# A change to a kernel

A Trainium2 kernel in Tile. Each change is traced through the code before it is run; then its result is given, and at the end why.

## The inputs

From the reference program:

~~~python
D_MODEL = 1024
BATCH = 1
SEQ = 256
DEPTH = 1
CHUNK = 64
MIX_WIDTH = D_MODEL
CONV_A_WIDTH = D_MODEL // 4
CONV_A_K = 3
CONV_B_WIDTH = D_MODEL // 4
CONV_B_K = 31
SB_HEAD_DIM = 64
SB_HEADS = (MIX_WIDTH - CONV_A_WIDTH - CONV_B_WIDTH) // SB_HEAD_DIM
SB_WIDTH = SB_HEADS * SB_HEAD_DIM
SB_BLOCK = 128
D_FF = 4 * D_MODEL
IN_COLS = 3 * CONV_A_WIDTH + 2 * CONV_B_WIDTH + 3 * SB_WIDTH
RMS_EPS = 1e-6
LN_EPS = 1e-5
DEPTH_2 = 2
N_A_LAYERS = DEPTH_2 // 2
N_B_LAYERS = DEPTH_2 - N_A_LAYERS
RET_HEADS = 4
RET_QK_DIM = D_MODEL // RET_HEADS
RET_V_DIM = 2 * RET_QK_DIM
RET_CHUNK = 128
DIFF_HEAD_DIM = 64
DIFF_HEADS = D_MODEL // (2 * DIFF_HEAD_DIM)
Q_BLOCK = 128
D_FF_2 = ((8 * D_MODEL // 3 + 127) // 128) * 128
CONV_WIDTH = 3
ROPE_BASE = 10000.0
EPS = 1e-6
_drawn_inputs = setup_inputs
def setup_inputs(seed=0):
    out = dict(first_inputs(seed))
    for name, value in second_inputs(seed + 1).items():
        if name != "x":
            out[name + "_2"] = value
    return out
def setup_inputs(seed=0):
    import zlib
    import numpy as np
    out = dict(_drawn_inputs(seed))
    spreads = {}
    factors = {'ln_b_b': 3.476,
     'a_norm_post_2': 2.74,
     'kv_norm_2': 3.876,
     'b_norm_pre_2': 5.746,
     'b_norm_post_2': 16.257,
     'b_subln_2': 14.965,
     'ffn_norm_post_2': 3.316}
    for name, (base, spread) in spreads.items():
        noise = np.random.default_rng([zlib.crc32(name.encode()), seed]).standard_normal(out[name].shape)
        drawn = base * np.exp(spread * noise) if base else spread * noise
        out[name] = __import__('jax').numpy.asarray(drawn.astype(out[name].dtype))
    for name, factor in factors.items():
        out[name] = (out[name] * factor).astype(out[name].dtype)
    return out
~~~

## The kernel

This version passes the check below. Parts that the changes do not touch are left out, as marked.

~~~python
import heapq
import math
from contextlib import ExitStack
import concourse.bass as bass
import concourse.tile as tile
from concourse import mybir
from concourse._compat import with_exitstack
from concourse.masks import make_identity
F32 = mybir.dt.float32
F32R = mybir.dt.float32r
BF16 = mybir.dt.bfloat16
AF = mybir.ActivationFunctionType
ALU = mybir.AluOpType
AX = mybir.AxisListType
PSUM = bass.MemoryType.PSUM
P = 128
S = 256
D = 1024
KD = D // P
EPS = 1e-6
LN_EPS = 1e-5
FF = 4 * D
FF2 = 2816
NF = FF // P
NF2 = FF2 // P
RH = 4
DH = 8
LAG = 5
TAIL = 7
RING = 8
RAWS = 3
KEEP = 5
WARM = 32
HALVED = 6
HELD_CHUNKS = 2
URGENT = 8
BIGS = 5
LAM_INIT = 0.8 - 0.6 * math.exp(-0.3)
GAINS = ["g_ffn", "g_final", "a_norm_pre_2", "a_norm_post_2", "ffn_norm_pre_2:0",
# ... lines 40 to 45 left out
GA0 = SUB0 + 1
NCH = GA0 + KD
SBW = 384
COS0, SIN0, DEC0, ONE0, TRI0 = 0, 256, 512, 2048, 2048 + 2 * SBW
NCONST = TRI0 + 2 * P
V_AFTER = 1
MIX_KT = [4, 5, 6, 7, 0, 2, 3, 1]
def lagged(n, first):
    d = 0
    for i in range(first, n + LAG):
        if i < n:
            yield "up", i
        while d <= i - LAG:
            yield "down", d
            d += 1
def plan():
    u = []
    def ws(w, c):
        u.append(("ws", w, c))
    def xs(w, c):
        for j in range(4):
            u.append(("xs", w, c, j))
    def kt(w, i):
        u.append(("kt", w, i))
# ... lines 70 to 116 left out
    def __init__(self):
        self.fired = False
        self.waiters = []
class Op:
    def __init__(self, flow, prio, cost, lag, calls):
        self.prio, self.cost, self.lag, self.calls = prio, cost, lag, calls
        self.end = Ev()
        self.done = Ev()
class Flow:
    def __init__(self):
        self.now = 0.0
        self.seq = 0
        self.heap = []
        self.free = {}
        self.queue = {}
    def at(self, t, kind, fn):
        self.seq += 1
        heapq.heappush(self.heap, (t, kind, self.seq, fn))
    def fire(self, ev):
        ev.fired = True
        for w in ev.waiters:
            self.at(self.now, 0, w)
        ev.waiters = []
    def spawn(self, gen):
        done = Ev()
        def step():
            while True:
                try:
                    ev = next(gen)
                except StopIteration:
                    self.fire(done)
                    return
                if isinstance(ev, Op):
                    ev = ev.done
                if not ev.fired:
                    ev.waiters.append(step)
                    return
        self.at(self.now, 0, step)
        return done
    def op(self, engine, prio, cost, calls, lag=160.0):
        o = Op(self, prio, cost, lag, calls)
        self.seq += 1
        heapq.heappush(self.queue.setdefault(engine, []), (prio, self.seq, o))
        self.at(max(self.now, self.free.get(engine, 0.0)), 1, lambda: self.kick(engine))
        return o
    def kick(self, engine):
        q = self.queue[engine]
        if not q or self.free.get(engine, 0.0) > self.now:
            return
        _, _, o = heapq.heappop(q)
        for fn, a, k in o.calls:
            fn(*a, **k)
        end = self.now + o.cost
        self.free[engine] = end
        self.at(end, 0, lambda: self.fire(o.end))
        self.at(end + o.lag, 0, lambda: self.fire(o.done))
        self.at(end, 1, lambda: self.kick(engine))
    def run(self):
        while self.heap:
            self.now, _, _, fn = heapq.heappop(self.heap)
            fn()
class Slots:
    def __init__(self, flow, n, make):
        self.flow, self.left, self.make = flow, n, make
        self.waiting = []
    def get(self, n=1):
        if self.waiting or self.left < n:
            ev = Ev()
            self.waiting.append((n, ev))
            yield ev
        else:
            self.left -= n
        got = [self.make() for _ in range(n)]
        return got[0] if n == 1 else got
    def put(self, n=1):
        self.left += n
        while self.waiting and self.waiting[0][0] <= self.left:
            k, ev = self.waiting.pop(0)
            self.left -= k
            self.flow.fire(ev)
CHAIN, ATT, EVAC, SPLIT, IDLE, MAIN = range(6)
class Acts:
    def __init__(self, both):
        self.both = both
        self.hi, self.lo = both[:, 0], both[:, 1]
        self.reset()
    def reset(self):
        self.ready = [[Ev(), Ev()], [Ev(), Ev()]]
        self.hi_in = [[Ev(), Ev()], [Ev(), Ev()]]
def size(ap):
    n = 1
    for s in ap.shape[1:]:
        n *= s
    return n
@with_exitstack
def chain_kernel(ctx: ExitStack, tc: tile.TileContext, x_in, wpack, gains, chan, small_rows, consts, out):
    nc = tc.nc
    flow = Flow()
    units = plan()
    counter = [0]
    def nm(base):
        counter[0] += 1
        return f"{base}_{counter[0]}"
    cpool = ctx.enter_context(tc.tile_pool(name="cpool", bufs=1))
    rawp = ctx.enter_context(tc.tile_pool(name="rawp", bufs=RAWS))
    ringp = ctx.enter_context(tc.tile_pool(name="ringp", bufs=RING))
    bigp = ctx.enter_context(tc.tile_pool(name="bigp", bufs=BIGS))
    tinyp = ctx.enter_context(tc.tile_pool(name="tinyp", bufs=24))
    bankp = ctx.enter_context(tc.tile_pool(name="bankp", bufs=8, space=PSUM))
    def slots(pool, n, shape, dt, tag):
        def make():
            return pool.tile(shape, dt, tag=tag, name=nm(tag), bufs=n)
        return Slots(flow, n, make)
    banks = slots(bankp, 8, [P, 512], F32, "bank")
    big = slots(bigp, BIGS, [P, D], F32, "big")
    raw = slots(rawp, RAWS, [P, 2 * D], F32, "raw")
    def make_unit():
        hi = ringp.tile([P, D], F32R, tag="hi", name=nm("hi"))
        lo = ringp.tile([P, D], F32R, tag="lo", name=nm("lo"))
        return hi, lo
    ring = Slots(flow, RING, make_unit)
    def tiny(n):
        return tinyp.tile([P, 4], F32, tag="tiny", name=nm("tiny"))[:, :n]
    def tt(p, out, a, b, op):
        return flow.op("dve", p, size(out) / 0.96 + 68, [(nc.vector.tensor_tensor, (out, a, b), {"op": op})])
    def stt(p, out, a, s, b, op0, op1):
        return flow.op("dve", p, size(out) / 0.96 + 129,
                       [(nc.vector.scalar_tensor_tensor, (out, a, s, b), {"op0": op0, "op1": op1})])
    def ts(p, out, a, s1, s2, op0, op1=None):
        kw = {"op0": op0}
        cost = size(out) / (0.96 if a.space == PSUM else 1.92) + 68 + 61 * sum(not isinstance(v, (float, type(None))) for v in (s1, s2))
        if op1 is not None:
            kw["op1"] = op1
        return flow.op("dve", p, cost, [(nc.vector.tensor_scalar, (out, a, s1, s2), kw)])
    def act(p, out, a, func, **kw):
        extra = 51 if a.space == PSUM else 94
        extra += 93 * sum(k in kw and not isinstance(kw[k], float) for k in ("scale", "bias", "accum_out"))
        return flow.op("act", p, size(out) / 1.2 + extra, [(nc.scalar.activation, (out, a, func), kw)])
    def pool(p, cost, fn, *a, **kw):
        return flow.op("pool", p, cost, [(fn, a, kw)])
    def load(dst, src, nbytes, more=0.0):
        return flow.op("dma", 0, nbytes / 340.0 + 60 + more, [(nc.sync.dma_start, (dst, src), {})], lag=2000.0)
    def mm(dst, lhsT, rhs, start, stop):
        return (nc.tensor.matmul, (dst,), {"lhsT": lhsT, "rhs": rhs, "start": start, "stop": stop})
    def pe(p, cost, calls):
        return flow.op("pe", p, cost, calls, lag=210.0)
    def tp(p, pairs):
        return pe(p, 96 * len(pairs) + 90, [(nc.tensor.transpose, (dst, src, ident), {}) for dst, src in pairs])
    def split_to(p, hi, lo, src):
        yield act(p, hi, src, AF.Copy)
        yield tt(p, lo, src, hi.bitcast(F32), ALU.subtract)
    def halves(ap):
        return [ap[:, 0:512], ap[:, 512:1024]]
    x_t = [cpool.tile([P, D], F32, tag=f"x{t}", name=f"x{t}") for t in range(2)]
    def load_x(t):
        return [load(x_t[t][:, c:c + 512], x_in[t * P:(t + 1) * P, c:c + 512], P * 512 * 4) for c in (0, 512)]
    x_ready = [load_x(0), None]
    def load_gain(i):
        g = yield from big.get()
        o = load(g, gains[i].partition_broadcast(P), P * D * 4)
        return g, o
    raw_at = {}
    unit_at = {}
    unit_hi = [Ev() for _ in units]
    unit_done = [Ev() for _ in units]
    state = {"pos": 0, "hold": None, "fine": False, "begun": False}
    def load_half(t, pair, c, more=0.0):
        cs = slice(c * D, (c + 1) * D)
        return load(t[:, cs], wpack[pair][:, cs], P * D * 4, more)
    def loader():
        for pair in range(1, len(units) // 2):
            t = yield from raw.get()
            if pair < HALVED:
                ops = [load_half(t, pair, c) for c in range(2)]
            else:
                ops = [load(t, wpack[pair], P * 2 * D * 4)] * 2
            raw_at[pair] = (t, ops, [2])
            flow.fire(pair_seen[pair])
            yield ops[1].end
    pair_seen = [Ev() for _ in range(len(units) // 2)]
    def split_one(i, src, left):
        hi, lo = unit_at[i]
        while state["hold"] is not None and i >= state["pos"] + KEEP:
            yield state["hold"]
        n = HELD_CHUNKS if state["hold"] is not None or state["fine"] else 1
        w = D // n
        for c in range(n):
            o = act(SPLIT, hi[:, c * w:c * w + w], src[:, c * w:c * w + w], AF.Copy)
        yield o
        flow.fire(unit_hi[i])
        for c in range(n):
            cs = slice(c * w, c * w + w)
            o = tt(SPLIT, lo[:, cs], src[:, cs], hi[:, cs].bitcast(F32), ALU.subtract)
        yield o
        left[0] -= 1
        if not left[0]:
            raw.put()
        flow.fire(unit_done[i])
    def splitter():
        for i in range(len(units)):
            unit_at[i] = yield from ring.get()
            yield pair_seen[i // 2]
            t, ops, left = raw_at[i // 2]
            yield ops[i % 2]
            flow.spawn(split_one(i, t[:, (i % 2) * D:(i % 2 + 1) * D], left))
    def take(kind, w):
        i = state["pos"]
        state["pos"] = i + 1
        assert units[i][0] == kind and units[i][1] == w, (i, units[i], kind, w)
        yield unit_hi[i]
        return unit_at.pop(i) + (unit_done[i],)
    def release(slot, op, n=1):
        def body():
            yield op
            slot.put(n)
        flow.spawn(body())
    ident = cpool.tile([P, P], F32, tag="ident", name="ident")
    make_identity(nc, ident)
    mhalf = cpool.tile([P, 4], F32, tag="mhalf", name="mhalf")
    nc.gpsimd.memset(mhalf, -0.5)
    ch = cpool.tile([P, GA0], F32, tag="ch", name="ch")
    sx = Acts(cpool.tile([P, 2, KD, S], F32R, tag="xhl", name="xhl"))
    junk = cpool.tile([P, 512], BF16, tag="junk", name="junk")
    warm = cpool.tile([P, 512], F32R, tag="warm", name="warm")
    nc.gpsimd.memset(warm.bitcast(F32), 0.0)
    def warm_up():
        b = yield from banks.get()
        for _ in range(WARM):
            if state["begun"]:
                break
            o = pe(IDLE, 1180 if flow.now == 0.0 else 430 if flow.now < 6100.0 else 230, [mm(b, warm[:, 0:P], warm, True, True)])
            yield o.end
        yield o
        banks.put()
    def rstd_of(p, v, width=1):
        r = tiny(width)
        yield pool(p, 470, nc.gpsimd.tensor_tensor, r, v, mhalf[:, :width], op=ALU.pow)
        return r
    def square(p, ss, i, src):
        return act(p, junk, src, AF.Square, scale=1.0 / 32.0, accum_out=ss[:, i:i + 1])
    def rstd_halves(p, srcs, ready):
        ss = tiny(2)
        ops = []
        for i in range(2):
            yield ready[i]
            ops.append(square(p, ss, i, srcs[i]))
        for o in ops:
            yield o
        v = tiny(1)
        yield ts(p, v, ss[:, 0:1], ss[:, 1:2], EPS, ALU.add, ALU.add)
        return (yield from rstd_of(p, v))
    def to_channels(p, t, half, xs, dst):
        pt = yield from banks.get()
        yield tp(p, [(pt[:, j * P:(j + 1) * P], xs[:, half * 512 + j * P:half * 512 + (j + 1) * P]) for j in range(4)])
        ksl = slice(half * 4, half * 4 + 4)
        tsl = slice(t * P, (t + 1) * P)
        p3 = pt.rearrange("p (k c) -> p k c", k=4)
        yield act(p, dst.hi[:, ksl, tsl], p3, AF.Copy)
        flow.fire(dst.hi_in[t][half])
        yield tt(p, dst.lo[:, ksl, tsl], p3, dst.hi[:, ksl, tsl].bitcast(F32), ALU.subtract)
        banks.put()
        flow.fire(dst.ready[t][half])
    def prenorm(t, xs, dests, ready):
        p = CHAIN + 0.1 * t
        r = yield from rstd_halves(p, halves(x_t[t]), ready)
        waits = []
        for n, ((g, gop), dst) in enumerate(dests):
            if not isinstance(g, list):
                g = halves(g)
            yield gop
            if n:
                for w in waits:
                    yield w
                waits = []
            for half in range(2):
                cs = slice(half * 512, half * 512 + 512)
                yield stt(p, xs[:, cs], x_t[t][:, cs], r, g[half], ALU.mult, ALU.mult)
                waits.append(flow.spawn(to_channels(p, t, half, xs, dst)))
            p = EVAC + 0.1 * t
        for w in waits:
            yield w
    def residual_add(t, acc, ready):
        ops = []
        for x, a, o in zip(halves(x_t[t]), acc, ready):
            yield o
            ops.append(tt(CHAIN + 0.1 * t, x, x, a, ALU.add))
        release(banks, ops[1], 2)
        return ops
    def residual_post(t, acc, ready, g, hg):
        p = CHAIN + 0.1 * t
        g, gop = g
        yield gop
        ss = tiny(2)
        xs, hs, gs = halves(x_t[t]), halves(hg), halves(g)
        yield ready[0]
        s0 = square(p, ss, 0, acc[0])
        def times_gain():
            yield s0
            yield tt(p, hs[0], acc[0], gs[0], ALU.mult)
# ... lines 416 to 429 left out
    def join(p, out, d):
        yield act(p, out, d[:, S:], AF.Copy)
        yield tt(p, out, d[:, :S], out, ALU.add)
    def wstat(dst, w, sx):
        hi, lo, whole = yield from take("ws", w)
# ... lines 435 to 438 left out
        for half in range(2):
# ... lines 440 to 442 left out
            if merged:
                for two in (ks[:2], ks[2:]):
                    o = pe(MAIN, 458, [mm(dst.rearrange("p (a c) -> p a c", a=2), h3[:, k, :], sx.both[:, :, k, :], k == 0, False) for k in two])
                    yield o.end
                for two in (ks[:2], ks[2:]):
                    o = pe(MAIN, 240, [mm(dst[:, S:], l3[:, k, :], sx.hi[:, k, :], False, k == KD - 1) for k in two])
                    yield o.end
            else:
                for k in ks:
                    o = pe(MAIN, 360, [
                        mm(dst, h3[:, k, :], sx.hi[:, k, :], k == 0, False),
                        mm(dst, h3[:, k, :], sx.lo[:, k, :], False, False),
                        mm(dst, l3[:, k, :], sx.hi[:, k, :], False, k == KD - 1)])
                    yield o.end
        release(ring, o)
        return o
    def xstat_mm(dst, u, j, t, sx):
        hi, lo, whole = u
        tsl = slice(t * P, (t + 1) * P)
        ks = [(2 * j + kk, slice(kk * 512, kk * 512 + 512)) for kk in range(2)]
        parts = (sx.hi_in[t][j // 2], sx.hi, hi), (whole, sx.hi, lo), (sx.ready[t][j // 2], sx.lo, hi)
        for n, (ev, a, b) in enumerate(parts):
            yield ev
            state["begun"] = True
            o = pe(MAIN, 454, [mm(dst, a[:, k, tsl], b[:, cs], n == 0 and k == 0, n == 2 and k == KD - 1) for k, cs in ks])
            yield o.end
        return o
    def xstat_tokens(w, sx, evacs):
        us = []
        for t in range(2):
            for c, evac in enumerate(evacs):
                d = yield from banks.get()
                for j in range(4):
                    if t == 0:
                        us.append((yield from take("xs", w)))
                    o = yield from xstat_mm(d, us[4 * c + j], j, t, sx)
                    if t == 1:
                        release(ring, o)
                flow.spawn(evac(t, d, o))
    def xstat(w, sx, evac):
        dst = yield from banks.get(2)
        ops = [None, None]
        for j in range(4):
            u = yield from take("xs", w)
            for t in range(2):
                ops[t] = yield from xstat_mm(dst[t], u, j, t, sx)
            release(ring, ops[1])
        for t in range(2):
            flow.spawn(evac(t, dst[t], ops[t]))
    def down_mm(acc, n, i, t, u, y, parts=(0, 1)):
        (hi, lo, whole), (yh, yl) = u, y
        yield whole
        tsl = slice(t * P, (t + 1) * P)
        first, last = i == 0, i == n - 1
# ... lines 497 to 504 left out
    class Down:
        def __init__(self, w, n, chain, sx, tail=TAIL):
            self.w, self.n, self.i, self.chain, self.sx = w, n, 0, chain, sx
            self.late_done = Ev()
            self.tail = tail
            self.late = []
            self.acc = None
# ... lines 512 to 540 left out
        def by_parts(self):
            ready = [Ev(), Ev()]
            flow.spawn(self.chain(1, self.acc[1], ready))
            for part in range(2):
                for i, u, y, free in self.late:
                    o = yield from down_mm(self.acc, self.n, i, 1, u, y, (part,))
                flow.spawn(self.tell(o[0], ready[part]))
            flow.fire(self.late_done)
        def tell(self, o, ev):
            yield o
            flow.fire(ev)
        def held(self, o, ev):
            yield o[0]
            state["hold"] = ev
            if self.sx is None:
                yield self.late_done
            else:
                for e in self.sx.ready[0]:
                    yield e
            state["hold"] = None
            flow.fire(ev)
        def then(self, ev, chain):
            yield ev
            yield from chain
        def let(self, o, free):
            release(ring, o[1])
            if free is not None:
                release(free, o[1])
    def simple_evac(fn):
        return fn
    def mix_phase(mp):
        t = yield from raw.get()
        ops = [load_half(t, 0, 0, 1700.0)]
        gch = mp.tile([P, KD], F32, tag="gch", name="gch")
        gop = load(gch, chan[:, GA0:GA0 + KD], P * KD * 4)
        ops.append(load_half(t, 0, 1))
        x_ready[1] = load_x(1)
        raw_at[0] = (t, ops, [2])
        flow.fire(pair_seen[0])
        flow.spawn(warm_up())
        flow.spawn(loader())
        flow.spawn(splitter())
        def first_half(p, t, half, xs):
            pt = yield from banks.get()
            yield tp(p, [(pt[:, j * P:(j + 1) * P], xs[:, half * 512 + j * P:half * 512 + (j + 1) * P]) for j in range(4)])
            yield gop
            ksl = slice(half * 4, half * 4 + 4)
            tsl = slice(t * P, (t + 1) * P)
            p3 = pt.rearrange("p (k c) -> p k c", k=4)
            g3 = gch[:, ksl].rearrange("p (k c) -> p k c", c=1)
            yield tt(SPLIT + 0.5 if half > t else p, p3, p3, g3.broadcast_to([P, 4, P]), ALU.mult)
            yield act(p, sx.hi[:, ksl, tsl], p3, AF.Copy)
            flow.fire(sx.hi_in[t][half])
            yield tt(SPLIT + 0.5 if half > t else p, sx.lo[:, ksl, tsl], p3, sx.hi[:, ksl, tsl].bitcast(F32), ALU.subtract)
            banks.put()
            flow.fire(sx.ready[t][half])
        def first(t, xs):
            p = CHAIN + 0.1 * t
            r = yield from rstd_halves(p, halves(x_t[t]), x_ready[t])
            waits = []
            for half in range(2):
                cs = slice(half * 512, half * 512 + 512)
                yield ts(p, xs[:, cs], x_t[t][:, cs], r, None, ALU.mult)
                waits.append(flow.spawn(first_half(p, t, half, xs)))
            for w in waits:
                yield w
            big.put()
        for t in range(2):
            xs = yield from big.get()
            flow.spawn(first(t, xs))
        one = mp.tile([P, 2 * SBW], F32, tag="one", name="one")
        tri = mp.tile([P, P], F32, tag="tri", name="stri")
        def late_loads():
            yield raw_seen2
            cop = load(ch, chan[:, 0:GA0], P * GA0 * 4)
            oop = load(one, consts[:, ONE0:ONE0 + 2 * SBW], P * 2 * SBW * 4)
            top = load(tri, consts[:, TRI0 + P:TRI0 + 2 * P], P * P * 4)
            yield cop
            yield oop
            yield top
            act(EVAC, identb, ident, AF.Copy)
            yield act(EVAC, trib, tri, AF.Copy)
        raw_seen2 = pair_seen[3]
        consts_in = flow.spawn(late_loads())
        betas = [mp.tile([P, 2, SBW], F32, tag=f"beta{n}", name=f"beta{n}") for n in range(2)]
        free_betas = list(betas)
        gam = mp.tile([P, 2, SBW], F32, tag="gam", name="gam")
        run = mp.tile([P, 2, SBW], F32, tag="run", name="run")
# ... lines 629 to 631 left out
        trib = mp.tile([P, P], BF16, tag="trib", name="trib")
        identb = mp.tile([P, P], BF16, tag="identb", name="identb")
        vp = mp.tile([P, 2, 4, 192], F32, tag="vp", name="vp")
        nc.gpsimd.memset(vp.rearrange("p t i (j c) -> p t i j c", j=3)[:, :, :, 1, :], 0.0)
        v_ready = [Ev(), Ev()]
        def v_evac(t, d, o):
            yield o
            src = d.rearrange("p (i j c) -> p i j c", i=4, j=2)
            yield act(EVAC, vp[:, t].rearrange("p i (j c) -> p i j c", j=3)[:, :, 0:3:2, :], src, AF.Copy)
            banks.put()
            flow.fire(v_ready[t])
        yh = mp.tile([P, KD, S], F32R, tag="yh", name="yh")
        yl = mp.tile([P, KD, S], F32R, tag="yl", name="yl")
        y_ready = [Ev() for _ in range(KD)]
        gpad = mp.tile([P, 2, S + 30], F32, tag="gpad", name="gpad")
        nc.gpsimd.memset(gpad[:, :, 0:30], 0.0)
        sgs = slots(mp, 2, [P, S], F32, "sg")
        glus = [Ev(), Ev()]
        def glu(t, d, o):
            yield o
            sg = yield from sgs.get()
            yield act(EVAC, sg, d[:, S:], AF.Sigmoid)
            yield tt(EVAC, sg, d[:, :S], sg, ALU.mult)
            banks.put()
            pt = yield from banks.get()
            yield tp(EVAC, [(pt[:, c * P:(c + 1) * P], sg[:, c * P:(c + 1) * P]) for c in range(2)])
            sgs.put()
            yield act(EVAC, gpad[:, :, 30 + t * P:30 + (t + 1) * P], pt[:, :S].rearrange("p (c s) -> p c s", c=2), AF.Copy)
            banks.put()
            flow.fire(glus[t])
        yield from xstat_tokens("w_in", sx, [glu])
        cb = mp.tile([P, 2, S], F32, tag="cb", name="cb")
        xn = gpad[:, :, 0:S]
        def conv_b():
            for g in glus:
                yield g
            yield consts_in
            o = None
            for j in range(31):
                for c in range(2):
                    if o is not None:
                        yield o.end
                    w = ch[:, CB0 + 31 * c + j:CB0 + 31 * c + j + 1]
                    if j == 0:
                        o = ts(IDLE, cb[:, c, :], gpad[:, c, j:j + S], w, ch[:, BB0 + c:BB0 + c + 1], ALU.mult, ALU.add)
                    else:
                        o = stt(IDLE, cb[:, c, :], gpad[:, c, j:j + S], w, cb[:, c, :], ALU.mult, ALU.add)
            yield o
            subs = []
            def norm(t):
                pt = yield from banks.get()
                yield tp(ATT, [(pt[:, c * P:(c + 1) * P], cb[:, c, t * P:(t + 1) * P]) for c in range(2)])
                st6 = mp.tile([P, 6], F32, tag=f"st6{t}", name=nm("st6"))
                yield flow.op("dve", ATT, 340, [(nc.vector.bn_stats, (), {"out": st6, "in_": pt[:, :S]})])
                mv = mp.tile([P, 2], F32, tag=f"mv{t}", name=nm("mv"))
                yield flow.op("dve", ATT, 80, [(nc.vector.bn_aggr, (), {"out": mv, "in_": st6})])
                v = tiny(1)
                yield ts(ATT, v, mv[:, 1:2], LN_EPS, None, ALU.add)
                r = yield from rstd_of(ATT, v)
                yield ts(ATT, xn[:, t, :], pt[:, :S], mv[:, 0:1], r, ALU.subtract, ALU.mult)
                banks.put()
            def swish(c):
                pt = yield from banks.get()
                yield tp(ATT, [(pt[:, t * P:(t + 1) * P], xn[:, t, c * P:(c + 1) * P]) for t in range(2)])
                sg = yield from sgs.get()
                g, b = ch[:, LG0 + c:LG0 + c + 1], ch[:, LB0 + c:LB0 + c + 1]
                o = act(ATT, sg, pt[:, :S], AF.Sigmoid, scale=g, bias=b)
                z = cb[:, c, :]
                yield ts(ATT, z, pt[:, :S], g, b, ALU.mult, ALU.add)
                yield o
                banks.put()
                yield tt(ATT, z, z, sg, ALU.mult)
                sgs.put()
                yield from split_to(ATT, yh[:, 2 + c, :], yl[:, 2 + c, :], z)
                flow.fire(y_ready[2 + c])
            for f in [flow.spawn(norm(t)) for t in range(2)]:
                yield f
            for c in range(2):
                subs.append(flow.spawn(swish(c)))
# ... lines 711 to 713 left out
        def sb_av(i, j, at, yp, beta, v_ok):
            cs = slice(j * 64, j * 64 + P)
            yield tp(ATT, [(at[:, b * P:(b + 1) * P], beta[:, j, c0:c0 + P]) for b, c0 in enumerate((0, P, 2 * P))])
            ah = yield from ahs.get()
            yield act(ATT, ah, at[:, 0:384], AF.Copy)
            yield v_ready[0]
            yield v_ready[1]
            if j == 1:
                yield v_ok
            yield pe(ATT, 650, [mm(yp[:, 0:S], vp[:, 0, i, cs], ah[:, 0:S], j == 0, False),
                                mm(yp[:, P:S], vp[:, 1, i, cs], ah[:, S:384], False, j == 1)])
            ahs.put()
        def stick(i, pr):
# ... lines 727 to 757 left out
            bgr.put()
            yield tt(ATT, bf[:, 0:2 * SBW - 1], bf[:, 0:2 * SBW - 1], rf[:, 1:2 * SBW], ALU.mult)
            brun.put()
            at0, at1, yp = yield from banks.get(3)
# ... lines 762 to 764 left out
            yield av1
            free_betas.append(beta)
            bbeta.put()
            yield from split_to(ATT, yh[:, 4 + i, :], yl[:, 4 + i, :], yp[:, :S])
            banks.put(3)
            flow.fire(y_ready[4 + i])
        def qk_evac(pp, o, dst):
            yield o
            yield act(EVAC, dst, pp[:, :S], AF.Copy)
            banks.put()
        for i in range(4):
            pr = []
            for what in range(2):
                pp = yield from banks.get()
                o = yield from wstat(pp[:, :S], "w_in", sx)
                d = yield from qks.get()
                pr.append((d, flow.spawn(qk_evac(pp, o, d))))
            flow.spawn(stick(i, pr))
            if i == V_AFTER:
                yield from xstat("w_in", sx, v_evac)
        def conv_a(c, banks3, o1, o2, o3):
            pc, ph, pb = banks3
            yield o1
            ac = mp.tile([P, S], F32, tag=f"ac{c}", name=nm("ac"))
            yield act(EVAC, ac, pc[:, :S], AF.Copy)
            banks.put()
            up = mp.tile([P, S + 2], F32, tag=f"up{c}", name=nm("up"))
            nc.gpsimd.memset(up[:, 0:2], 0.0)
            yield o2
            yield tt(EVAC, up[:, 2:], ph[:, :S], ac, ALU.mult)
            banks.put()
            yield consts_in
            ca = ac
            yield ts(EVAC, ca, up[:, 2:], ch[:, CA0 + 3 * c + 2:CA0 + 3 * c + 3], None, ALU.mult)
            for j in (1, 0):
                yield stt(EVAC, ca, up[:, j:j + S], ch[:, CA0 + 3 * c + j:CA0 + 3 * c + j + 1], ca, ALU.mult, ALU.add)
            yield o3
            yield tt(EVAC, ca, pb[:, :S], ca, ALU.mult)
            banks.put()
            yield from split_to(EVAC, yh[:, c, :], yl[:, c, :], ca)
            flow.fire(y_ready[c])
        for c in range(2):
            trio, ops = [], []
            evs = [Ev() for _ in range(3)]
            pc = yield from banks.get()
            o1 = yield from wstat(pc[:, :S], "w_in", sx)
            ph = yield from banks.get()
            o2 = yield from wstat(ph[:, :S], "w_in", sx)
            pb = yield from banks.get()
            o3 = yield from wstat(pb[:, :S], "w_in", sx)
            flow.spawn(conv_a(c, (pc, ph, pb), o1, o2, o3))
        g_ffn = yield from load_gain(G_FFN)
        def chain(t, acc, o):
            xs = yield from big.get()
            ops = yield from residual_add(t, acc, o)
            yield from prenorm(t, xs, [(g_ffn, sx)], ops)
            big.put(2 if t == 1 else 1)
# ... lines 822 to 824 left out
    def chain_post(t, acc, o, g_post, dests):
        xs = yield from big.get()
        ops = yield from residual_post(t, acc, o, g_post, xs)
        yield from prenorm(t, xs, dests, ops)
        big.put(1 + (1 + len(dests) if t == 1 else 0))
    def ff_phase(fp):
# ... lines 831 to 836 left out
        f8 = [fp.tile([P, 8, S], F32R, tag=f"f8{c}", name=f"f8{c}") for c in "hl"]
        nat = fp.tile([P, 2, D], F32, tag="nat", name="nat")
# ... lines 839 to 842 left out
            def nat_evac(t, d, o):
                yield o
                n = nat[:, t, cs]
                yield act(EVAC, n, d, AF.Relu)
                banks.put()
                yield tt(EVAC, n, n, n, ALU.mult)
                pt = yield from banks.get()
                yield tp(EVAC, [(pt[:, j * P:(j + 1) * P], n[:, j * P:(j + 1) * P]) for j in range(4)])
                tsl = slice(t * P, (t + 1) * P)
                yield from split_to(EVAC, f8[0][:, ks, tsl], f8[1][:, ks, tsl], pt.rearrange("p (k c) -> p k c", k=4))
                banks.put()
                flow.fire(r8[c][t])
# ... lines 855 to 858 left out
        def evac(pp, o, y):
            yield o
            rl = yield from rls.get()
            yield from join(EVAC, rl, pp)
            banks.put()
            yield stt(EVAC, rl, rl, 0.0, rl, ALU.max, ALU.mult)
            yield from split_to(EVAC, y[0], y[1], rl)
            rls.put()
# ... lines 867 to 869 left out
        def chain(t, acc, o):
            xs = yield from big.get()
            ops = yield from residual_add(t, acc, o)
            r = yield from rstd_halves(CHAIN + 0.1 * t, halves(x_t[t]), ops)
            g, gop = g_final
            yield gop
            ops = [stt(CHAIN + 0.1 * t, xh_, xh_, r, g_, ALU.mult, ALU.mult) for xh_, g_ in zip(halves(x_t[t]), halves(g))]
            yield from prenorm(t, xs, [(a_pre, sx)], ops)
            big.put(3 if t == 1 else 1)
# ... lines 879 to 887 left out
    def preload(func):
        return act(IDLE, junk[:, 0:1], mhalf[:, 0:1], func)
    def both_of(evs):
        for e in evs:
            yield e
    def ret_phase(rp):
        cosb = rp.tile([P, 1, S], F32, tag="cos", name="cosb")
        sinb = rp.tile([P, 1, S], F32, tag="sin", name="sinb")
# ... lines 896 to 898 left out
        oh = rp.tile([P, 16, S], F32R, tag="oh", name="oh")
        ol = rp.tile([P, 16, S], F32R, tag="ol", name="ol")
        o_ready = [[Ev(), Ev()] for _ in range(RH)]
        vs = Slots(flow, 1, lambda: [rp.tile([P, 2, 512], F32R, tag=f"v{c}", name=nm("v")) for c in "hl"])
        qs = [Slots(flow, 1, lambda w=w: rp.tile([P, 2, S], F32, tag=f"q{w}", name=nm("q"))) for w in range(2)]
        rots = Slots(flow, 1, lambda: [rp.tile([P, 2, S], F32, tag=f"rot{c}", name=nm("rot")) for c in "csq"])
        pds = Slots(flow, 1, lambda: [rp.tile([P, 384], d, tag=f"pd{c}", name=nm("pd")) for c, d in (("f", F32), ("h", F32R), ("l", F32R))])
# ... lines 906 to 923 left out
        def scores(h, q, k, qr, kr, out_ev, dec, dop):
# ... lines 925 to 942 left out
            out_ev.append(pd)
        def values(h, t, pd, v, sg, sg_done, other):
            pdh, pdl = pd[1], pd[2]
            od = yield from banks.get()
# ... lines 947 to 972 left out
        def tail(h, pd_ev, pd_box, v, v_in, sg_box, sg_ev):
            yield pd_ev
            for e in v_in:
                yield e
            for t in range(2):
                yield sg_ev[t]
                flow.spawn(values(h, t, pd_box[0], v, sg_box[t], sg_ev[t], None))
# ... lines 980 to 987 left out
            def v_evac(t, d, o, v=v, v_in=v_in):
                yield o
                yield from split_to(EVAC, v[0][:, t, :], v[1][:, t, :], d)
                banks.put()
                flow.fire(v_in[t])
# ... lines 993 to 995 left out
            def g_evac(t, d, o, sg_box=sg_box, sg_ev=sg_ev):
                yield o
                sg_box[t] = yield from sgs.get()
                yield act(EVAC, sg_box[t], d, AF.Silu)
                banks.put()
                flow.fire(sg_ev[t])
# ... lines 1002 to 1021 left out
    def conv_phase(layer, fp, gain_ids, chain_of):
# ... lines 1023 to 1026 left out
        cvs = Slots(flow, 3, lambda: [fp.tile([P, S], F32, tag=f"cv{c}", name=nm("cv"), bufs=3) for c in range(2)])
        sums = Slots(flow, 2, lambda: [fp.tile([P, S], F32, tag=f"sum{c}", name=nm("sum"), bufs=2) for c in range(2)])
        nat = fp.tile([P, 2, D], F32, tag="nat", name="nat")
        n_ready = [[Ev(), Ev()], [Ev(), Ev()]]
        def conv(p, ps, cv, gu, i):
            c0 = FC0 + (layer * 44 + gu * NF2 + i) * 4
            yield act(p, cv, ps, AF.Identity, scale=ch[:, c0 + 2:c0 + 3], bias=ch[:, c0 + 3:c0 + 4])
            for j in (1, 0):
                sh = 2 - j
                yield stt(p, cv[:, sh:], ps[:, 0:S - sh], ch[:, c0 + j:c0 + j + 1], cv[:, sh:], ALU.mult, ALU.add)
# ... lines 1037 to 1067 left out
        def nat_evac_of(c):
            def nat_evac(t, d, o):
                yield o
                yield act(EVAC, nat[:, t, c * 512:(c + 1) * 512], d, AF.Copy)
                banks.put()
                flow.fire(n_ready[c][t])
            return nat_evac
# ... lines 1075 to 1080 left out
        def early(i, y):
            pp = yield from banks.get()
            yield from gate(pp, None, None, i, y, i)
# ... lines 1084 to 1095 left out
    def diff_phase(dp, sb):
        rowt = dp.tile([P, 256], F32, tag="rowt", name="rowt")
        tri = dp.tile([P, 1, P], F32, tag="tri", name="tri")
        r_op = load(rowt, small_rows.partition_broadcast(P), P * 256 * 4)
        t_op = load(tri[:, 0, :], consts[:, TRI0:TRI0 + P], P * P * 4)
        nlam = dp.tile([P, 1], F32, tag="nlam", name="nlam")
        subg = dp.tile([P, 1], F32, tag="subg", name="subg")
        def lam():
            yield r_op
            lv = rowt[:, 0:256].rearrange("p (a b c) -> p a b c", a=2, b=2)
            lprod = dp.tile([P, 2, 64], F32, tag="lprod", name="lprod")
            yield tt(EVAC, lprod, lv[:, :, 0, :], lv[:, :, 1, :], ALU.mult)
            lsum = dp.tile([P, 2], F32, tag="lsum", name="lsum")
            yield flow.op("dve", EVAC, 200, [(nc.vector.tensor_reduce, (lsum, lprod), {"axis": AX.X, "op": ALU.add})])
            lexp = dp.tile([P, 2], F32, tag="lexp", name="lexp")
            yield act(EVAC, lexp, lsum, AF.Exp)
            yield stt(EVAC, nlam, lexp[:, 1:2], LAM_INIT, lexp[:, 0:1], ALU.subtract, ALU.subtract)
            yield ts(EVAC, subg, ch[:, SUB0:SUB0 + 1], 1.0 - LAM_INIT, None, ALU.mult)
        yh = dp.tile([P, KD, S], F32R, tag="yh", name="dyh")
        yl = dp.tile([P, KD, S], F32R, tag="yl", name="dyl")
        qks = [Slots(flow, 2, lambda w=w: dp.tile([P, S], F32, tag=f"q{w}", name=nm("q"), bufs=2))
# ... lines 1117 to 1120 left out
        def evac(pp, o, d, p, merged):
            yield o
            if merged:
                yield from join(p, d, pp)
            else:
                yield act(p, d, pp[:, :S], AF.Copy)
            banks.put()
# ... lines 1128 to 1212 left out
        v = dp.tile([P, 2, D], F32, tag="v", name="dv")
        v_in = [Ev() for _ in range(4)]
        def v_evac_of(c):
            def v_evac(t, d, o):
                yield o
                yield act(EVAC, v[:, t, c * 512:c * 512 + 512], d, AF.Copy)
                banks.put()
                flow.fire(v_in[2 * c + t])
            return v_evac
# ... lines 1222 to 1235 left out
        def coarse():
            yield heads[-1]
            state["fine"] = False
# ... lines 1239 to 1243 left out
    def last_chain(t, acc, o, g):
        hg = yield from big.get()
        ops = yield from residual_post(t, acc, o, g, hg)
        for half in range(2):
            yield ops[half]
            cs = slice(half * 512, half * 512 + 512)
            load(out[t * P:(t + 1) * P, cs], x_t[t][:, cs], P * 512 * 4)
        big.put()
    def main():
        with tc.tile_pool(name="mixp", bufs=1, reuse_waits="tile") as mp:
            yield from mix_phase(mp)
        with tc.tile_pool(name="ffp", bufs=1, reuse_waits="tile") as fp:
            yield from ff_phase(fp)
        with tc.tile_pool(name="retp", bufs=1, reuse_waits="tile") as rp:
            yield from ret_phase(rp)
        with tc.tile_pool(name="bresp", bufs=1, reuse_waits="tile") as bp:
            sb = Acts(bp.tile([P, 2, KD, S], F32R, tag="bhl", name="bhl"))
            with tc.tile_pool(name="cf0p", bufs=1, reuse_waits="tile") as fp:
                yield from conv_phase(0, fp, (F0_POST, KV_G, B_PRE), lambda f_post, kv_g, b_pre: (
                    lambda t, acc, o: chain_post(t, acc, o, f_post, [(kv_g, sx), (b_pre, sb)])))
            with tc.tile_pool(name="difp", bufs=1, reuse_waits="tile") as dp:
                yield from diff_phase(dp, sb)
        with tc.tile_pool(name="cf1p", bufs=1, reuse_waits="tile") as fp:
            yield from conv_phase(1, fp, (F1_POST,), lambda g: (lambda t, acc, o: last_chain(t, acc, o, g)))
    flow.spawn(main())
    with tc.manual_schedule():
        flow.run()
    assert state["pos"] == len(units), (state, units[state["pos"] - 1], len(units), flow.now, banks.left, banks.waiting, big.left, ring.left, raw.left)
def _weight(inputs, name):
    import numpy as np
    base, _, idx = name.partition(":")
    a = np.asarray(inputs[base])
    return a[int(idx or 0)] if a.ndim == 3 else a
# ... lines 1277 to 1293 left out
    def put(at, a, per):
        a = np.asarray(a).reshape(per, -1, P)
        n = a.shape[1]
        c[:, at:at + n * per] = a.transpose(2, 1, 0).reshape(P, n * per)
# ... lines 1298 to 1320 left out
        diag = np.where(i >= j, np.exp(lg * np.maximum(i - j, 0.0)), 0.0) / 16.0
# ... lines 1322 to 1330 left out
def kernel(**inputs):
# ... lines 1332 to 1347 left out
    args = [nc.dram_tensor(n, a.shape, F32, kind="ExternalInput").ap() for n, a in arrays.items()]
    res = nc.dram_tensor("out_0_dram", (S, D), F32, kind="ExternalOutput").ap()
# ... lines 1350 to 1354 left out
~~~

## The check

Each version is built for the chip and then run in the instruction-level simulator with its race detector on. The run must end, and the outputs must be finite and agree with the reference within bounds. A version can fail by a data race, a semaphore race, a deadlock, NaN or inf, wrong values, a read of memory that it has not written, or a refusal by the build. The simulator fills memory that was never written with NaN and refuses most reads of bytes that still belong to an earlier tile. Tile gives a tile its slot at its first write; tiles of one tag take their slots in the order in which the code first writes them, while other ready work may be reordered; a deadlock over slots is found when the kernel is built. The race detector takes semaphore waits and drains, with what follows from them, as order. Queue order serves between TensorE's matmuls and transposes, except in the row-tile case below; on another engine it does not order a compute instruction's write after an earlier compute instruction's read, whatever the distance. It also counts as data races, when nothing orders them, two engines on one PSUM bank and 32-partition quadrant, reads included; two matmuls from different row tiles of one tiling mode into one bank and quadrant; and two Pool instructions in which different Q7 cores both read or both write the same 16 partitions, the cores being counted from each operand's start partition. A wait on an engine's compute instruction covers its earlier compute instructions. Most reads of SBUF or PSUM bytes last written under another tensor's name are refused, padding included.

## Change 1, to the kernel above

~~~diff
--- before.py
+++ after.py
@@ -133,6 +133,8 @@
         self.seq += 1
         heapq.heappush(self.heap, (t, kind, self.seq, fn))
     def fire(self, ev):
+        if ev.fired:
+            return
         ev.fired = True
         for w in ev.waiters:
             self.at(self.now, 0, w)
@@ -270,7 +272,17 @@
     x_t = [cpool.tile([P, D], F32, tag=f"x{t}", name=f"x{t}") for t in range(2)]
     def load_x(t):
         return [load(x_t[t][:, c:c + 512], x_in[t * P:(t + 1) * P, c:c + 512], P * 512 * 4) for c in (0, 512)]
-    x_ready = [load_x(0), None]
+    def side_load(dst, src, nbytes):
+        return flow.op("dma2", 0, nbytes / 340.0 + 400, [(nc.scalar.dma_start, (dst, src), {})], lag=2000.0)
+    def load_first_x():
+        src = x_in[0:P, :]
+        a = load(x_t[0][:, 0:512], src[:, 0:512], P * 512 * 4)
+        g = side_load(gch, chan[:, GA0:GA0 + KD], P * KD * 4)
+        b = side_load(x_t[0][:, 512:], src[:, 512:], P * 512 * 4)
+        return [a, b], g
+    gch = cpool.tile([P, KD], F32, tag="gch", name="gch")
+    x_first, gop = load_first_x()
+    x_ready = [x_first, None]
     def load_gain(i):
         g = yield from big.get()
         o = load(g, gains[i].partition_broadcast(P), P * D * 4)
@@ -312,13 +324,29 @@
         if not left[0]:
             raw.put()
         flow.fire(unit_done[i])
+    def split_first(src, left, ops):
+        hi, lo = unit_at[0]
+        cols = [slice(0, 512), slice(512, D)]
+        for cs, landed in zip(cols, ops):
+            yield landed
+            yield act(CHAIN, hi[:, cs], src[:, cs], AF.Copy)
+            flow.fire(unit_hi[0])
+        for cs in cols:
+            o = tt(SPLIT, lo[:, cs], src[:, cs], hi[:, cs].bitcast(F32), ALU.subtract)
+        yield o
+        left[0] -= 1
+        flow.fire(unit_done[0])
     def splitter():
         for i in range(len(units)):
             unit_at[i] = yield from ring.get()
             yield pair_seen[i // 2]
             t, ops, left = raw_at[i // 2]
+            src = t[:, (i % 2) * D:(i % 2 + 1) * D]
+            if i == 0:
+                flow.spawn(split_first(src, left, ops[0]))
+                continue
             yield ops[i % 2]
-            flow.spawn(split_one(i, t[:, (i % 2) * D:(i % 2 + 1) * D], left))
+            flow.spawn(split_one(i, src, left))
     def take(kind, w):
         i = state["pos"]
         state["pos"] = i + 1
@@ -456,18 +484,20 @@
                     yield o.end
         release(ring, o)
         return o
-    def xstat_mm(dst, u, j, t, sx):
+    def xstat_mm(dst, u, j, t, sx, low_last=False):
         hi, lo, whole = u
         tsl = slice(t * P, (t + 1) * P)
         ks = [(2 * j + kk, slice(kk * 512, kk * 512 + 512)) for kk in range(2)]
         parts = (sx.hi_in[t][j // 2], sx.hi, hi), (whole, sx.hi, lo), (sx.ready[t][j // 2], sx.lo, hi)
+        if low_last:
+            parts = parts[0], parts[2], parts[1]
         for n, (ev, a, b) in enumerate(parts):
             yield ev
             state["begun"] = True
             o = pe(MAIN, 454, [mm(dst, a[:, k, tsl], b[:, cs], n == 0 and k == 0, n == 2 and k == KD - 1) for k, cs in ks])
             yield o.end
         return o
-    def xstat_tokens(w, sx, evacs):
+    def xstat_tokens(w, sx, evacs, low_last=False):
         us = []
         for t in range(2):
             for c, evac in enumerate(evacs):
@@ -475,7 +505,7 @@
                 for j in range(4):
                     if t == 0:
                         us.append((yield from take("xs", w)))
-                    o = yield from xstat_mm(d, us[4 * c + j], j, t, sx)
+                    o = yield from xstat_mm(d, us[4 * c + j], j, t, sx, low_last)
                     if t == 1:
                         release(ring, o)
                 flow.spawn(evac(t, d, o))
@@ -570,9 +600,7 @@
         return fn
     def mix_phase(mp):
         t = yield from raw.get()
-        ops = [load_half(t, 0, 0, 1700.0)]
-        gch = mp.tile([P, KD], F32, tag="gch", name="gch")
-        gop = load(gch, chan[:, GA0:GA0 + KD], P * KD * 4)
+        ops = [[load(t[:, c:c + 512], wpack[0][:, c:c + 512], P * 512 * 4, 850.0) for c in (0, 512)]]
         ops.append(load_half(t, 0, 1))
         x_ready[1] = load_x(1)
         raw_at[0] = (t, ops, [2])
@@ -594,20 +622,42 @@
             yield tt(SPLIT + 0.5 if half > t else p, sx.lo[:, ksl, tsl], p3, sx.hi[:, ksl, tsl].bitcast(F32), ALU.subtract)
             banks.put()
             flow.fire(sx.ready[t][half])
-        def first(t, xs):
-            p = CHAIN + 0.1 * t
-            r = yield from rstd_halves(p, halves(x_t[t]), x_ready[t])
-            waits = []
+        r_t = mp.tile([P, 2], F32, tag="rt", name="rt")
+        r_in = [Ev(), Ev()]
+        ones = mp.tile([P, P], F32, tag="ones", name="ones")
+        nc.gpsimd.memset(ones, 1.0)
+        diag = mp.tile([P, S], F32, tag="diag", name="diag")
+        r_row = mp.tile([P, S], F32, tag="rrow", name="rrow")
+        r_sq = mp.tile([P, S], F32, tag="rsq", name="rsq")
+        def factor(t):
+            p = EVAC + 0.1 * t
+            ss = tiny(2)
+            ops = []
+            for i, xs in enumerate(halves(x_t[t])):
+                yield x_ready[t][i]
+                ops.append(square(p, ss, i, xs))
+            for o in ops:
+                yield o
+            v = tiny(1)
+            yield ts(p, v, ss[:, 0:1], ss[:, 1:2], EPS, ALU.add, ALU.add)
+            yield pool(p, 470, nc.gpsimd.tensor_tensor, r_t[:, t:t + 1], v, mhalf[:, :1], op=ALU.pow)
+            flow.fire(r_in[t])
+            yield ts(p, diag[:, t * P:(t + 1) * P], ident, r_t[:, t:t + 1], None, ALU.mult)
+        def factors():
+            for f in [flow.spawn(factor(t)) for t in range(2)]:
+                yield f
+            pt = yield from banks.get()
+            yield pe(EVAC, 560, [mm(pt[:, :S], ones, diag, True, True)])
+            yield act(EVAC, r_row, pt[:, :S], AF.Copy)
+            yield act(EVAC, r_sq, pt[:, :S], AF.Square)
+            banks.put()
+        def first(t):
             for half in range(2):
-                cs = slice(half * 512, half * 512 + 512)
-                yield ts(p, xs[:, cs], x_t[t][:, cs], r, None, ALU.mult)
-                waits.append(flow.spawn(first_half(p, t, half, xs)))
-            for w in waits:
-                yield w
-            big.put()
+                yield x_ready[t][half]
+                flow.spawn(first_half(CHAIN + 0.1 * t, t, half, x_t[t]))
         for t in range(2):
-            xs = yield from big.get()
-            flow.spawn(first(t, xs))
+            flow.spawn(first(t))
+        factors_in = flow.spawn(factors())
         one = mp.tile([P, 2 * SBW], F32, tag="one", name="one")
         tri = mp.tile([P, P], F32, tag="tri", name="stri")
         def late_loads():
@@ -637,7 +687,8 @@
         def v_evac(t, d, o):
             yield o
             src = d.rearrange("p (i j c) -> p i j c", i=4, j=2)
-            yield act(EVAC, vp[:, t].rearrange("p i (j c) -> p i j c", j=3)[:, :, 0:3:2, :], src, AF.Copy)
+            yield r_in[t]
+            yield act(EVAC, vp[:, t].rearrange("p i (j c) -> p i j c", j=3)[:, :, 0:3:2, :], src, AF.Identity, scale=r_t[:, t:t + 1])
             banks.put()
             flow.fire(v_ready[t])
         yh = mp.tile([P, KD, S], F32R, tag="yh", name="yh")
@@ -650,8 +701,9 @@
         def glu(t, d, o):
             yield o
             sg = yield from sgs.get()
-            yield act(EVAC, sg, d[:, S:], AF.Sigmoid)
-            yield tt(EVAC, sg, d[:, :S], sg, ALU.mult)
+            yield r_in[t]
+            yield act(EVAC, sg, d[:, S:], AF.Sigmoid, scale=r_t[:, t:t + 1])
+            yield stt(EVAC, sg, d[:, :S], r_t[:, t:t + 1], sg, ALU.mult, ALU.mult)
             banks.put()
             pt = yield from banks.get()
             yield tp(EVAC, [(pt[:, c * P:(c + 1) * P], sg[:, c * P:(c + 1) * P]) for c in range(2)])
@@ -659,7 +711,7 @@
             yield act(EVAC, gpad[:, :, 30 + t * P:30 + (t + 1) * P], pt[:, :S].rearrange("p (c s) -> p c s", c=2), AF.Copy)
             banks.put()
             flow.fire(glus[t])
-        yield from xstat_tokens("w_in", sx, [glu])
+        yield from xstat_tokens("w_in", sx, [glu], True)
         cb = mp.tile([P, 2, S], F32, tag="cb", name="cb")
         xn = gpad[:, :, 0:S]
         def conv_b():
@@ -770,7 +822,8 @@
             flow.fire(y_ready[4 + i])
         def qk_evac(pp, o, dst):
             yield o
-            yield act(EVAC, dst, pp[:, :S], AF.Copy)
+            yield factors_in
+            yield tt(EVAC, dst, pp[:, :S], r_row, ALU.mult)
             banks.put()
         for i in range(4):
             pr = []
@@ -786,7 +839,7 @@
             pc, ph, pb = banks3
             yield o1
             ac = mp.tile([P, S], F32, tag=f"ac{c}", name=nm("ac"))
-            yield act(EVAC, ac, pc[:, :S], AF.Copy)
+            yield tt(EVAC, ac, pc[:, :S], r_sq, ALU.mult)
             banks.put()
             up = mp.tile([P, S + 2], F32, tag=f"up{c}", name=nm("up"))
             nc.gpsimd.memset(up[:, 0:2], 0.0)
@@ -798,6 +851,7 @@
             yield ts(EVAC, ca, up[:, 2:], ch[:, CA0 + 3 * c + 2:CA0 + 3 * c + 3], None, ALU.mult)
             for j in (1, 0):
                 yield stt(EVAC, ca, up[:, j:j + S], ch[:, CA0 + 3 * c + j:CA0 + 3 * c + j + 1], ca, ALU.mult, ALU.add)
+            yield tt(EVAC, ca, ca, r_row, ALU.mult)
             yield o3
             yield tt(EVAC, ca, pb[:, :S], ca, ALU.mult)
             banks.put()
~~~

### Trace

1. Hunks in order.
- `fire`: returns early when the event has already fired.
- x load: `side_load` on `nc.scalar`. Half 1 of `x_t[0]` and `gch` move to queue "dma2", and `gch` moves to `cpool`.
- `split_first`: unit 0 is split in two 512-column pieces, with `unit_hi[0]` fired after each. `splitter` sends `i == 0` there.
- `xstat_mm`/`xstat_tokens`: `low_last` swaps parts 1 and 2.
- `mix_phase`: the first weight unit loads as two 512-column DMAs of cost extra 850.
- `first`/`factor`/`factors`: raw x is transposed; rstd goes to `r_t`, `diag`, `r_row`, `r_sq`, using one bank.
- `v_evac`, `glu`, `qk_evac`, `conv_a`: the scaling is applied at evacuation.

2. `fire` made idempotent. A second `flow.fire(unit_hi[0])` does nothing. Waiters are therefore released by the first call, which follows the copy of columns 0:512 only. Question: does any waiter of `unit_hi[0]` read columns 512:1024 of `hi`?

3. The consumer. `take` does `yield unit_hi[i]` and returns `(hi, lo, whole)`. In `xstat_mm` with j = 0, `ks` is (0, 0:512) and (1, 512:1024). Part 0 is `sx.hi_in[t][0], sx.hi, hi`. One `pe` op carries both matmuls: k=0 reads `hi[:, 0:512]`, k=1 reads `hi[:, 512:1024]`. `kick` issues both calls together. Nothing waits on a second event; `whole` (`unit_done[0]`) guards only the `lo` part, which `low_last` puts last. So only the flow's clock decides whether the second copy is issued before the matmul. The clock can be worked out.

4. DMA times. 512 columns are 262144 bytes, 771 ns.
- Queue "dma": x half 0 runs 0 to 831, done 2831. Weight piece A costs 771+60+850 = 1681, runs 831 to 2512, done 4512. Piece B runs 2512 to 4193, done 6193.
- Queue "dma2": `gch` runs 0 to 412, done 2412. x half 1 costs 1171, ends 1583, done 3583.

All are enqueued before the first kick at time 0, since `main` steps as kind 0 and kicks are kind 1.

5. PE and ACT times.
- Warm-up: 0 to 1180, then 430 each; one ends at 2900.
- `first_half(t=0, half=0)` is spawned at 2831. Its transposes run 2900 to 3374 (cost 474), done 3584.
- The gain multiply on DVE costs 601: 3584 to 4185, done 4345.
- ACT: the Square of half 0 takes 2831 to 3445, that of half 1 takes 3583 to 4197 (614 each). The `sx.hi` copy starts at 4345, costs 478, ends 4823, done 4983, and then `hi_in[0][0]` fires.
- `split_first`: piece A landed at 4512, but ACT is busy until 4823. The copy of `hi[:, 0:512]` runs 4823 to 5344, done 5504. `unit_hi[0]` fires at 5504.
- Then `yield landed` for piece B holds `split_first` until 6193. The copy into `hi[:, 512:1024]` cannot be issued before that.

6. The first main matmul. At 5504 `take` returns and `hi_in[0][0]` is already fired, so the MAIN op is queued at 5504. The PE ran half 1's transposes from 3804 to 4278, then warm-up ops ending 4708, 5138 and 5568. At 5568 `state["begun"]` stops the warm-up and the MAIN op is kicked. So the k=1 matmul reading `hi[:, 512:1024]` is issued at about 5568, some 600 ns ahead of the write of those columns. Could small errors in the arithmetic close this gap? The latest possible delay on the PE is one 430 ns warm-up op, giving 5934, still under 6193. The piece B bound is firm.

7. What the builder makes of that. The calls run inside `tc.manual_schedule()` in the flow's order. Tile derives dependencies from accesses in program order, so the k=1 matmul gets no dependency on the later copy; the copy instead waits on the matmul as a write after a read. The tile `hi` has its slot from the first write to 0:512, but this is the first use of that ring slot, and nothing else has written columns 512:1024. The matmul therefore reads bytes that were never written. For t = 0, j = 0 this holds on every run, as it is fixed at build time.

8. Other loads. Two DMA queues on sync and scalar with separate tiles or disjoint columns: Tile places the waits. `gch` is loaded by `side_load` before `yield gop`, and its consumer in `first_half` yields it. This closes.

9. `raw.put` is missing in `split_first`. `left` starts at 2. Unit 1 loads 4193 to 5795, done 7795, and then its `split_one` decrements. Unit 0's `lo` subtracts follow soon after 6193, the second copy ending about 6.9 us, so unit 1 is normally last and does the `put`. No leak is shown.

10. `factors`. `ones` is written by memset, `diag` per t by `ts`, and both are awaited before `mm(pt[:, :S], ones, diag, True, True)`. The product summed over partitions gives r for each token in every row, which is right. Output is 256 fp32 columns, inside one bank. `r_sq` is r squared by `AF.Square`.

11. Scalings. `glu`: sigmoid takes `scale=r_t`, and `scalar_tensor_tensor` multiplies by r with one PSUM tensor input; the Trainium skill allows at most one such input on VectorE. `qk_evac` and `conv_a` pair one PSUM input with an SBUF row. In `conv_a`, `r_sq` covers pc and ph, and the later `r_row` covers pb, r cubed in all. `conv_a` does not yield `factors_in`, but it is spawned after the four q/k pairs and the V pass, long after `r_sq` is issued. These values are right.

12. Spans. `factor` reads `x_t`, and residual adds rewrite `x_t` far later with Tile's tracking. New SBUF tiles are about 0.5 + 3×1 KiB per partition, small; the total cannot be formed from the printed lines.

13. Weighing. The one fault is certain and the earliest in the run: `unit_hi[0]` is released after half the unit, and the first token matmul reads the other half before its copy exists in the program. The bytes are unwritten NaN fill, so a refusal for an unwritten read comes ahead of NaN in an output. Forecast: a read of memory that was never written.

Verdict before the run: it reads memory that it has not written, or goes out of bounds (chance of passing: 5 in 100).

### Result

The version read memory that it had not written, or went out of bounds.

~~~text
RuntimeError: Attempt to read data for sbuf tensor hi_5_117 (id: 34) accessed memory that's uninitialized
~~~

## Trying a fix

Steps 6 and 7 found it: `hi_5_117` is unit 0's `hi`, released by the looped `flow.fire(unit_hi[0])` before columns 512:1024 are written. The single release needs both copies issued; firing after the loop supplies that and keeps the split loads and copies.

~~~diff
--- before.py
+++ after.py
@@ -331,5 +331,5 @@
             yield landed
             yield act(CHAIN, hi[:, cs], src[:, cs], AF.Copy)
-            flow.fire(unit_hi[0])
+        flow.fire(unit_hi[0])
         for cs in cols:
             o = tt(SPLIT, lo[:, cs], src[:, cs], hi[:, cs].bitcast(F32), ALU.subtract)
~~~

Both `hi` copies now precede the first main matmul in program order, so Tile makes it wait for them; `unit_done[0]` already covers `lo`. No tile or bank is added. The remaining risks are the unchecked parts of the change: the missing `raw.put`, safe while unit 1 finishes last, and the moved rstd scaling, whose powers of r come out right. A fault hidden behind the early stop is possible but unlikely. Chance of passing: 87 in 100.

The patched version passed the check.

The pass confirms that one release after both `hi` copies cures the fault; the patched version was not run on a chip. The patch gives up the release on the first 512 columns; the two loads and two copies stay. The early return in `fire` stays too; `unit_hi[0]` never needed it, since the old `fire` emptied `ev.waiters` at its first call. One place to mend is `split_first`, which would leave the raw slot held if unit 0 finished last.

## Why change 1 failed

The deciding rule comes from the code and the message: every column that a matmul reads must be written earlier in the issued program, because an event of the flow orders only what was issued before it fired.

Before the change, `split_one` handled unit 0 and fired `unit_hi[i]` only after yielding the last copy of the whole unit.

A chip would be harmed too: by the code, the matmul would multiply whatever bytes that slot held (not run).

The trace in hindsight. Steps 3 to 7 decided it: the wait on `unit_hi[0]`, the two matmuls in one op, and the clock. Recounted, 831, 4512, 4823, 5504, 5568 and 6193 all hold. The cause forecast is the one reported.

One statement in step 10 is false: `ones` and `diag`, "both are awaited". Only `diag` is, through the yielded `ts` and the spawned factors. The `ones` memset is issued directly, with no yield; Tile orders the matmul after it. Step 2 also credits the change with making `fire` idempotent. A second call already released nobody, because `spawn` adds no waiter to an event that has fired; the first call released the consumer with or without the early return.

The patched version keeps all the rest of change 1, so its pass settles, for the simulator and this schedule, the points of steps 8 to 12, including the missing `raw.put` and the unawaited `r_sq` in `conv_a`. Those had rested partly on timing and left-out lines.

To carry over. When a load or copy is split into pieces and one event releases the consumer, check which bytes each consumer instruction reads, and that the events it waits on let it be issued only after every piece it reads has been issued.
